# A change to a kernel

A Trainium2 kernel in raw Bass. Each change is traced through the code before it is run; then its result is given, and at the end why.

## The inputs

From the reference program:

~~~python
D_MODEL = 1024
BATCH = 1
SEQ = 256
DEPTH = 2
GRID_W = 64
CTX_LEN = 256
EPS = 1e-6
N_MOD = 6
HEAD_DIM = 64
N_Q_HEADS = 8
N_KV_HEADS = 2
Q_PER_KV = N_Q_HEADS // N_KV_HEADS
WINDOW = 128
ATTN_BLOCK = 128
BAND = 3 * ATTN_BLOCK
ROPE_BASE = 10000.0
FNET_GROUPS = 4
FNET_GROUP_DIM = 128
FNET_WIDTH = FNET_GROUPS * FNET_GROUP_DIM
HYENA_WIDTH = 512
HYENA_ORDER = 2
SHORT_CONV = 3
FILTER_EMB = 33
FILTER_BANDS = (FILTER_EMB - 1) // 2
FILTER_HIDDEN = 64
DECAY_TARGET = 1e-2
FAST_DECAY_PCT = 0.3
SLOW_DECAY_PCT = 1.5
ATTN_WIDTH = N_Q_HEADS * HEAD_DIM
KV_WIDTH = N_KV_HEADS * HEAD_DIM
N_BRANCHES = 3
Q_OFF = 0
K_OFF = Q_OFF + ATTN_WIDTH
V_OFF = K_OFF + KV_WIDTH
F_OFF = V_OFF + KV_WIDTH
H_OFF = F_OFF + FNET_WIDTH
G_OFF = H_OFF + (HYENA_ORDER + 1) * HYENA_WIDTH
IN_WIDTH = G_OFF + N_BRANCHES * D_MODEL
N_EXPERTS = 16
N_GROUPS = 4
EXPERTS_PER_GROUP = N_EXPERTS // N_GROUPS
TOP_K = 2
EXPERT_FF = 1024
EXPERT_BLOCK = 128
~~~

The reference program's inputs, by name, type and shape:

~~~text
x: float32 [1, 256, 1024]
c: float32 [1, 1024]
ctx: float32 [1, 256, 1024]
c_ctx: float32 [1024]
w_mod: float32 [2, 1024, 6144]
b_mod: float32 [2, 6144]
norm_mix: float32 [2, 1024]
norm_ffn: float32 [2, 1024]
w_in: float32 [2, 1024, 5888]
attn_sink: float32 [2, 8]
conv_w: float32 [2, 3, 1536]
conv_b: float32 [2, 1536]
filt_w1: float32 [2, 33, 64]
filt_b1: float32 [2, 64]
filt_freq: float32 [2, 64]
filt_w2: float32 [2, 64, 64]
filt_b2: float32 [2, 64]
filt_w3: float32 [2, 64, 2048]
hyena_bias: float32 [2, 2, 512]
w_branch_attn: float32 [2, 512, 1024]
w_branch_fnet: float32 [2, 512, 1024]
w_branch_hyena: float32 [2, 512, 1024]
w_out: float32 [2, 1024, 1024]
w_router: float32 [1024, 16]
b_router: float32 [16]
w_exp_gate: float32 [2, 16, 1024, 1024]
w_exp_up: float32 [2, 16, 1024, 1024]
w_exp_down: float32 [2, 16, 1024, 1024]
norm_final: float32 [1024]
~~~

## The kernel

This version passes the check below. Parts that the changes do not touch are left out, as marked.

~~~python
from contextlib import ExitStack
import concourse.bass as bass
from concourse import mybir
F32 = mybir.dt.float32
F32R = mybir.dt.float32r
I32 = mybir.dt.int32
ALU = mybir.AluOpType
ACT = mybir.ActivationFunctionType
AX = mybir.AxisListType
P = 128
D = 1024
KB = D // P
SEQ = 256
DEPTH = 2
# ... lines 15 to 26 left out
EARLY_BANK = 5
# ... lines 28 to 50 left out
def early_blocks(l):
    return [tb for tb in tokens_of(l) if l + 1 == DEPTH or tb in tokens_of(l + 1)]
GOT_EARLY = [1, 3]
GOT_LATE = [2, 3]
def first_chunk(l):
    T = tokens_of(l)
    out = [("row", 0), ("row", 1)]
    for tb in T:
# ... lines 59 to 67 left out
    T = tokens_of(l)
    S = list(range(len(T) // 2))
# ... lines 70 to 79 left out
        for tb in T:
            job("act", "in", l, c, tb)
        for tb in late_rows(l) if c == "x2" else ():
            for half in range(2):
                job("dve", "hT", l, 0, tb, half)
    for tb in T:
        job("act", "in", l, "q", tb)
    for tb in range(4):
        job("act", "in", l, "kv", tb)
    for tb in T:
        job("act", "in", l, "f", tb)
    for tb in range(4):
        job("act", "kT", l, tb)
    for tb in T:
# ... lines 94 to 117 left out
    for tb in T:
# ... lines 119 to 126 left out
    for tb in T:
# ... lines 128 to 152 left out
FILTER_STEPS = 8
# ... lines 154 to 176 left out
def hybrid_kernel(nc, A, out):
# ... lines 178 to 181 left out
    for l in range(DEPTH):
        for g in range(FILTER_STEPS if l else 0):
# ... lines 184 to 187 left out
    DONE = {n: i + 1 for i, n in enumerate(order)}
# ... lines 189 to 197 left out
    for l in range(DEPTH):
# ... lines 199 to 202 left out
        for br, (g, wb) in enumerate((("ga", "w_branch_attn"), ("gf", "w_branch_fnet"), ("gh", "w_branch_hyena"))):
# ... lines 204 to 222 left out
    SPLIT_NO = {key: i for i, (key, _) in enumerate(SPLIT)}
    ctx = ExitStack()
    with ctx:
        def sb(name, shape, dt=F32):
            return ctx.enter_context(nc.sbuf_tensor(name, shape, dt))
        def sem(name):
            return ctx.enter_context(nc.semaphore(name))
        bank = [ctx.enter_context(nc.psum_tensor(f"bank{i}", [P, 512], F32)) for i in range(8)]
# ... lines 231 to 235 left out
        hT = sb("hT", [P, KB, 512])
# ... lines 237 to 239 left out
        mixed = sb("mixed", [P, 7168])
# ... lines 241 to 252 left out
        def lent(a, n):
            return ring[:, M + a:M + a + n]
        z = lent(0, 6144).rearrange("p (t c n) -> p t c n", t=4, c=3)
        hT_flat = hT[:, :, :].rearrange("p k n -> p (k n)")
        filt_pm = [[lent(at, 2048).rearrange("p (s t n) -> p s t n", s=2, t=2) for at in (at0, at1)]
                   for at0, at1 in ((0, 3072), (8192, 10240))]
        filt_abs = [[[a.rearrange("p (t n) -> p t n", t=2) for a in two] for two in layer]
                    for layer in (((lent(8704, 1024), lent(2048, 1024)), (lent(9728, 1024), lent(5120, 1024))),
                                  ((hT_flat[:, 2048:3072], hT_flat[:, 0:1024]),
                                   (hT_flat[:, 3072:4096], hT_flat[:, 1024:2048])))]
        merged = lent(0, 4096).rearrange("p (t n) -> p t n", t=4)
        spectra = lent(6144, 5120).rearrange("p (o b n) -> p o b n", o=2, b=5)
        made_spectra = [spectra, mixed[:, 0:5120].rearrange("p (o b n) -> p o b n", o=2, b=5)]
        hstages = [lent(at, 1024).rearrange("p (i n) -> p i n", i=2) for at in (6144, 4096)]
        gate_buf = lent(8192, 4096).rearrange("p (t n) -> p t n", t=4)
        merge_tmp = lent(7168, 512)
        out_tmp = lent(7680, 512)
        hid = [a.rearrange("p (i n) -> p i n", i=4) for a in (lent(11264, 1024), mixed[:, 2560:3584])]
        pq = lent(11264, 1024).rearrange("p (i n) -> p i n", i=2)
        hy_bias = lent(11264, 1024).rearrange("p (o n) -> p o n", o=2)
        w3 = [mixed[:, at:at + 1024].rearrange("p (o n) -> p o n", o=2) for at in (0, 6144)]
        decay = [t.rearrange("p (i n) -> p i n", i=2) for t in (mixed[:, 1024:2048], work[:, 6144:7168])]
        feats = [mixed[0:33, 2304:2560], work[0:33, 7168:7424]]
# ... lines 276 to 282 stand in the diff
        scale_shift = work[:, 0:4096].rearrange("p (s j n) -> p s j n", s=2, j=2)
        A_bc, B_bc = scale_shift[:, :, 0, :], scale_shift[:, :, 1, :]
        G_bc = work[:, 4096:6144].rearrange("p (s n) -> p s n", s=2)
        unit_sums = {2: (work[:, 4096:6144], lent(6144, 2048)), 3: (work[:, 4096:6144], mixed[:, 3072:5120]),
                     4: (mixed[:, 3072:5120],), 5: (x[:, 2:4, :].rearrange("p t n -> p (t n)"),)}
        hrow = work[:, 6144:8192].rearrange("p (i n) -> p i n", i=2)
        h2row = [hrow[:, 0, :], hrow[:, 1, :], mixed[:, 4096:5120], mixed[:, 5120:6144]]
        four, four_d = work[:, 3072:4096], work[:, 5632:6016]
        P_buf = work[:, 0:3120].rearrange("p (i g n) -> p i g n", i=3, g=2)
# ... lines 292 to 297 left out
        conv_w = [mixed[:, at:at + 2048].rearrange("p (j n) -> p j n", j=4) for at in (5120, 3072)]
        qrow = work[:, 6144:8192].rearrange("p (t n) -> p t n", t=4)
        got_a = lent(0, 4096).rearrange("p (i n) -> p i n", i=4)
        got_b = lent(4096, 4096).rearrange("p (i n) -> p i n", i=4)
        qT = mixed[:, 0:2048].rearrange("p (j n) -> p j n", j=4)
        yhT = mixed[:, 0:2048].rearrange("p (j n) -> p j n", j=4)
        kT = mixed[:, 2048:2560]
        vrow = mixed[:, 2560:3072].rearrange("p (t n) -> p t n", t=4)
        yaT = mixed[:, 3072:5120].rearrange("p (j n) -> p j n", j=4)
        frow = mixed[:, 3072:5120].rearrange("p (t n) -> p t n", t=4)
        yfT = mixed[:, 5120:7168].rearrange("p (j n) -> p j n", j=4)
        branch_T = [yaT, yfT, yhT]
        xs = mixed[:, 0:2048].rearrange("p (i n) -> p i n", i=2)
        place = [mixed[:, at:at + 512].rearrange("p (t n) -> p t n", t=4) for at in (0, 3072)]
        slot_no = mixed[:, 512:640]
        silu = mixed[:, 4096:5120].rearrange("p (i n) -> p i n", i=2)
        hexp = mixed[:, 5120:6144].rearrange("p (i n) -> p i n", i=2)
# ... lines 315 to 329 left out
        final_w = mixed[:, 2048:3072]
        final_rows = mixed[:, 0:2048].rearrange("p (i n) -> p i n", i=2)
# ... lines 332 to 336 left out
        branch_lo = [parts(f"branch_lo{br}", [P, 4, 512], mixed_at + 4 * at) for br, at in enumerate((3072, 5120, 0))]
# ... lines 338 to 346 left out
        frows = mixed[0:3 * DEPTH, 3072:3072 + P].rearrange("p (h n) -> p h n", h=2)
        frow_id = mixed[0:3 * DEPTH, 3200:3200 + 3 * DEPTH]
# ... lines 349 to 353 left out
        rt = mixed[:, 6144:7168].rearrange("p (i n) -> p i n", i=16)
        rt4 = mixed[:, 640:768].rearrange("p (i n) -> p i n", i=8)
        rt1 = mixed[:, 768:800].rearrange("p (i n) -> p i n", i=8)
# ... lines 357 to 387 left out
        mm_done = sem("mm_done")
        act_took = sem("act_took")
        dve_took = sem("dve_took")
# ... lines 391 to 395 left out
        ab_loaded = sem("ab_loaded")
# ... lines 397 to 414 left out
        hT_high = sem("hT_high")
# ... lines 416 to 462 left out
        combined = sem("combined")
# ... lines 464 to 470 left out
        T_BEFORE = [0, 4]
# ... lines 472 to 475 left out
        def group_stage(g):
            at = 2048 if g else 4608
            return mixed[:, at:at + CH], mixed[:, at + CH:at + 2 * CH]
# ... lines 479 to 530 left out
        def _(sp):
# ... lines 532 to 535 left out
            def conv_weights(l, c):
                if c == 2:
                    sp.wait_ge(conv_done, 3 * T_BEFORE[l] + len(tokens_of(l)))
# ... lines 539 to 541 left out
            def conv_rows(l, c, s):
                i = 3 * T_BEFORE[l] + c * len(tokens_of(l)) + 2 * s
# ... lines 544 to 567 left out
            for l in range(DEPTH):
# ... lines 569 to 638 left out
                with sp.If(busiest > P):
                    sp.wait_ge(w_used, (l + 1) * PER_LAYER)
                    def load_all(e, done):
                        if done is not None:
                            sp.wait_ge(o["d"], done)
                        for c, (name, half) in enumerate(EXPERT_CHUNKS):
# ... lines 645 to 659 left out
        def _(pool):
# ... lines 661 to 711 left out
            for seq, loaded in ((0, ab_loaded), (1, ab_second)):
# ... lines 713 to 720 left out
            for l in range(DEPTH):
# ... lines 722 to 726 left out
                pool.wait_ge(conv_done, 3 * (T_BEFORE[l] + len(T)))
# ... lines 728 to 737 left out
                pool.wait_ge(y_ready, 2 * (T_BEFORE[l] + len(T)))
# ... lines 739 to 759 left out
                pool.dma_start(B_bc, rows_of(l, 3)).then_inc(ab_loaded, 16)
                pool.dma_start(A_bc, rows_of(l, 4)).then_inc(ab_loaded, 16)
                for k, tb in enumerate(T):
# ... lines 763 to 767 left out
                for b in range(2):
                    pool.wait_ge(h2_stored[b], 16 * (T_BEFORE[l] + len(T)) // 2)
# ... lines 770 to 777 left out
                pool.wait_ge(scattered, 16 * 2 * (T_BEFORE[l] + len(T)))
# ... lines 779 to 842 left out
                early = early_blocks(l)
                gather_outputs(early, len(early), GOT_EARLY[l])
                if l + 1 < DEPTH:
                    pool.dma_start(B_bc, rows_of(l + 1, 0)).then_inc(ab_loaded, 16)
                    pool.dma_start(A_bc, rows_of(l + 1, 1)).then_inc(ab_loaded, 16)
                    gather_outputs(late_rows(l + 1), len(T), GOT_LATE[l])
                    for tb in range(2):
                        pool.wait_ge(combined, tb + 1)
# ... lines 851 to 857 left out
        def _(act):
            took = [0]
            def take(name):
# ... lines 861 to 863 left out
                return bank[(DONE[name] - 1) % N_BANK]
# ... lines 865 to 867 left out
            for i, name in enumerate(("filt_b1", "filt_freq", "filt_b2")):
# ... lines 869 to 874 left out
            def squares(ph, tbs, ready):
                for k, tb in enumerate(tbs):
                    ready(k)
                    dump = [hrow[:, i, :] for i in range(2)]
                    if k >= len(dump):
                        act.wait_ge(squared, SQUARES[ph] + k + 1 - len(dump))
                    nc.scalar.activation(dump[k % len(dump)], x[:, tb, :], ACT.Square,
                                         accum_out=stat[:, 0, k:k + 1]).then_inc(squared, 1)
            def square_of(ph, k, tb, out):
                nc.scalar.activation(out, x[:, tb, :], ACT.Square, accum_out=stat[:, 0, k:k + 1]).then_inc(squared, 1)
            def root(ph, at, nt, n=0):
                act.wait_ge(var_ready, ROOTS[ph] + n + 1)
                nc.scalar.activation(stat[:, 2, at:at + nt], stat[:, 1, at:at + nt], ACT.Sqrt).then_inc(root_ready, 1)
# ... lines 888 to 905 left out
            def high_parts(l, tb, half, name, out_sem):
                act.wait_ge(mm_done, DONE[name])
                b = bank[(DONE[name] - 1) % N_BANK]
# ... lines 909 to 919 left out
            def weigh(l, tbs, v):
                act.wait_ge(got_ready, v)
                for tb in tbs:
                    k = tokens_of(l).index(tb)
                    act.wait_ge(got_loaded[k], 32 * (l + 1))
                    nc.scalar.activation(got_a[:, k, :], got_a[:, k, :], ACT.Copy, scale=w_tok[:, 0, k:k + 1])\
                        .then_inc(scaled, 1)
            def filter_step(l, g):
                if g < 2:
                    rows = slice(0, 64 if g == 0 else P)
                    act.wait_ge(sin_in, 2 * l + g + 1)
                    nc.scalar.activation(hid[l][rows, 2 + g, :], hid[l][rows, 0, :], ACT.Sin).then_inc(sin_out, 1)
                if g in (2, 3):
                    o = g - 2
                    for sign in (1, 0):
                        for tt in range(2):
                            act.wait_ge(dve_took, TAKEN[("f3", l, o, sign, tt)])
                            nc.scalar.activation(filt_abs[l][o][sign][:, tt, :], filt_pm[l][o][:, sign, tt, :], ACT.Abs)\
                                .then_inc(diff_abs, 1)
                if g in (5, 7):
                    o = g // 7
                    b = take(("fr", l, o))
                    nc.scalar.activation(rnorm[l][o], b[:, :], ACT.Copy).then_inc(act_took, 1)
            for kind, *what in OPENING:
                if kind == "filter":
                    filter_step(*what)
                    if what == [0, 4]:
                        squares(0, range(4), lambda k: act.wait_ge(x_loaded, 32))
                        root(0, 0, 4)
                    if what == [0, 5]:
                        for _ in split_high(("in", 0, "v")):
                            pass
# ... lines 952 to 960 stand in the diff
                for tb in T:
                    rows_high(tb)
                if late_rows(l):
                    weigh(l - 1, late_rows(l), GOT_LATE[l - 1])
                def late_square(tb):
                    act.wait_ge(combined, T_BEFORE[l - 1] + tb + 1)
                    square_of(2 * l, tb, tb, got_a[:, tb, :])
                hstage = hstages[l]
                i = 3 * T_BEFORE[l]
                if l == 0:
                    act.wait_ge(spec_stored[0], 16)
                for c, name in enumerate(("v", "x1", "x2")):
                    ahead = split_high(("in", l, ("x1", "x2", "q")[c]))
                    begin, end = (len(T) - 1, len(T)) if c == 0 else (0, len(T) // 2)
                    for k, tb in enumerate(T):
                        if k == begin:
                            for _ in range(3):
                                next(ahead)
                            if c == 0 and late_rows(l):
                                late_square(late_rows(l)[0])
                        if k == end:
                            next(ahead)
# ... lines 983 to 993 left out
                    if c == 0 and late_rows(l):
                        late_square(late_rows(l)[1])
                        root(2 * l, 2, 2, 1)
# ... lines 997 to 1000 left out
                for _ in range(3):
                    next(ahead)
# ... lines 1003 to 1010 left out
                next(ahead)
                ahead = split_high(("in", l, "f"))
                for _ in range(3):
                    next(ahead)
# ... lines 1015 to 1021 left out
                for _ in range(3):
                    next(ahead)
                act.wait_ge(conv_done, 3 * T_BEFORE[l] + 2 * len(T))
                for k, tb in enumerate(T):
                    if k == len(T) // 2:
                        next(ahead)
# ... lines 1028 to 1038 left out
                for s in range(len(T) // 2):
                    for g in range(5):
# ... lines 1041 to 1043 left out
                        if g > 0:
                            b = take(("fy", l, s, g - 1))
                            if g == 1:
                                act.wait_ge(conv_done, 3 * (T_BEFORE[l] + len(T)))
# ... lines 1048 to 1050 left out
                pb = NH // NKV * T_BEFORE[l]
# ... lines 1052 to 1095 left out
                for tb in T:
                    for half in range(2):
                        high_parts(l, tb, half, ("mT", l, tb, half), mT_high)
                    for _ in range(4 // len(T)):
                        next(ahead)
                for k, tb in enumerate(T):
                    act.wait_ge(dve_took, TAKEN[("o", l, 1, tb)])
                    square_of(2 * l + 1, k, tb, h2row[k])
                    root(2 * l + 1, k, 1, k)
# ... lines 1105 to 1131 left out
                def take_xs(e, par):
                    for half in range(2):
                        act.wait_ge(xt_mm, e * 2 + (2 * Lb + half + 1))
                        nc.scalar.activation(xsT_hi[:, par, 4 * half:4 * half + 4, :],
                                             bank[2 + half][:, :].rearrange("p (k n) -> p k n", k=4), ACT.Copy)\
                            .then_inc(xt_hi, 1)
                def gate(e):
                    act.wait_ge(w_used, ready_at(e, 3) + Wb)
                    if isinstance(e, int) and e == 0:
                        for b in range(2):
                            act.wait_ge(h2_stored[b], 16 * (T_BEFORE[l] + len(T)) // 2)
                    if not (isinstance(e, int) and e + Lb == 0):
                        act.wait_ge(h_done, e * 2 + 2 * Lb)
                    for n in range(2):
                        nc.scalar.activation(silu[:, n, :], bank[2 + 2 * n][:, :], ACT.Silu).then_inc(silu_done, 1)
                def expert(e, par):
                    for p in range(turns(e)):
# ... lines 1149 to 1154 left out
                        if p == min(9, turns(e) - 1):
                            for half in range(2):
                                act.wait_ge(ht_mm, e * 2 + (2 * Lb + half + 1))
                                nc.scalar.activation(hexpT_hi[:, par, 4 * half:4 * half + 4, :],
                                                     bank[6 + half][:, :].rearrange("p (k n) -> p k n", k=4), ACT.Copy)\
# ... lines 1160 to 1167 left out
                take_xs(0, 0)
                expert(0, 0)
                expert(1, 1)
                with act.Fori(1, NE // 2 - 1) as i:
                    expert(i * 2, 0)
                    expert(i * 2 + 1, 1)
                expert(NE - 2, 0)
                expert(NE - 1, 1)
                high(NE, 10)
# ... lines 1177 to 1182 stand in the diff
                with act.If(busiest > P):
                    with act.Fori(0, OVER_BLOCKS[l] * NE) as k:
                        act.wait_ge(o["xt"], k + 1)
                        for half in range(2):
                            t = nc.scalar.activation(over_xT[:, 4 * half:4 * half + 4, :],
                                                     bank[2 + half][:, :].rearrange("p (k n) -> p k n", k=4), ACT.Copy)
                        t.then_inc(o["xe"], 1)
                        act.wait_ge(o["gu"], k + 1)
                        for n in range(2):
                            t = nc.scalar.activation(silu[:, n, :], bank[2 + 2 * n][:, :], ACT.Silu)
                        t.then_inc(o["s"], 1)
                        act.wait_ge(o["ht"], k + 1)
                        for half in range(2):
                            t = nc.scalar.activation(over_hT[:, 4 * half:4 * half + 4, :],
                                                     bank[6 + half][:, :].rearrange("p (k n) -> p k n", k=4), ACT.Copy)
                        t.then_inc(o["he"], 1)
                    act.wait_ge(o["d"], OVER_BLOCKS[l] * NE)
                if l + 1 < DEPTH:
# ... lines 1201 to 1211 stand in the diff
                square_of(4, k, k, hrow[:, k, :])
                root(4, k, 1, k)
        @block.vector
        def _(dve):
            steps = [0]
            took = [0]
            def link(ins):
                steps[0] += 1
                ins.then_inc(dve_step, 1)
                dve.wait_ge(dve_step, steps[0])
            def take(name):
# ... lines 1223 to 1225 left out
                return bank[(DONE[name] - 1) % N_BANK]
            def TT(o, a, b, op):
                return nc.vector.tensor_tensor(o, a, b, op)
            def modulation(g):
# ... lines 1230 to 1236 left out
                ins = TT(rows, bank[MOD_BANK][:, :], rows, ALU.add)
# ... lines 1238 to 1243 left out
            def add_unit(l, br, kind, q):
# ... lines 1245 to 1250 left out
                    dve.wait_ge(c_ready, 1)
                if k == 0 and g > 2:
                    dve.wait_ge(mod_summed, g - 2)
                dve.wait_ge(loaded, v)
                for i, to in enumerate(unit_sums[g]):
                    by = c_act[:, k, i:i + 1]
                    if k == 0:
                        ins = nc.vector.tensor_scalar(to, src, by, None, ALU.mult)
                    else:
# ... lines 1260 to 1270 stand in the diff
                dve.wait_ge(dve_took, took[0])
                link(nc.vector.tensor_scalar(h1, h0, INV_2PI, MAGIC, ALU.mult, ALU.add))
                link(nc.vector.tensor_scalar(h1, h1, -MAGIC, None, ALU.add))
                for part in TWO_PI:
# ... lines 1275 to 1282 stand in the diff
                    nc.vector.tensor_scalar(hid[l][:, 2, :], hid[l][:, 3, :], side, None, ALU.mult).then_inc(hid_ready, 1)
            def taps(l, o):
                pm = filt_pm[l][o]
                dve.wait_ge(taps_loaded[l], 48)
                for sign in (1, 0):
                    for tt in range(2):
                        b = take(("f3", l, o, sign, tt))
                        TT(pm[:, sign, tt, :], b[:, :], decay[l][:, tt, :], ALU.mult).then_inc(dve_took, 1)
                        yield
                sizes = filt_abs[l][o]
# ... lines 1293 to 1301 left out
            def modulated(row, k, tb):
                link(nc.vector.scalar_tensor_tensor(out=row, in0=x[:, tb, :], scalar=stat[:, 3, k:k + 1],
                                                    in1=A_bc[:, tb // 2, :], op0=ALU.mult, op1=ALU.mult))
                TT(row, row, B_bc[:, tb // 2, :], ALU.add).then_inc(rows_ready, 1)
            def tap_spectra(l, o, beside=()):
                dve.wait_ge(act_took, TAKEN[("fr", l, o)])
                for k in range(5):
                    b = take(("fk", l, o, k))
                    TT(made_spectra[l][:, o, k, :], b[:, :], rnorm[l][o], ALU.mult).then_inc(dve_took, 1)
                    dve.wait_ge(dve_took, took[0])
                    for _ in beside:
                        break
            def filter_step(l, g):
                if g < 2:
                    hidden_layer(l, g)
                elif g in (2, 3):
                    for _ in taps(l, g - 2):
                        pass
                elif g in (4, 6):
                    tap_norm(l, g // 6)
                else:
                    tap_spectra(l, g // 7)
            def inverse_rms(ph, at, nt, n=0):
                cols = slice(at, at + nt)
                s0, s1, s2, s3, s4 = (stat[:, i, cols] for i in range(5))
                dve.wait_ge(squared, SQUARES[ph] + at + nt)
                nc.vector.tensor_scalar(s1, s0, 1.0 / D, EPS, ALU.mult, ALU.add).then_inc(var_ready, 1)
                dve.wait_ge(root_ready, ROOTS[ph] + n + 1)
                link(nc.vector.reciprocal(s3, s2))
                link(TT(s4, s3, s3, ALU.mult))
                link(TT(s4, s4, s1, ALU.mult))
                link(nc.vector.tensor_scalar(s4, s4, -0.5, 1.5, ALU.mult, ALU.add))
                link(TT(s3, s3, s4, ALU.mult))
# ... lines 1335 to 1340 left out
            def first_rows():
                yield
                dve.wait_ge(ab_loaded, 32)
                for tb in range(2):
                    modulated(hrow[:, tb, :], tb, tb)
# ... lines 1346 to 1352 left out
            for kind, *what in OPENING:
                if kind == "filter":
                    if what == [0, 5]:
                        inverse_rms(0, 0, 4)
# ... lines 1357 to 1359 left out
                    else:
                        filter_step(*what)
# ... lines 1362 to 1365 left out
            def low_parts(l, tb, half, name, lo, in_sem, v):
                b = take(name)
                dve.wait_ge(in_sem, v)
                TT(lo[:, tb, 4 * half:4 * half + 4, :], b[:, :].rearrange("p (k n) -> p k n", k=4),
                   hT_hi[:, 4 * half:4 * half + 4, tb * P:(tb + 1) * P].bitcast(F32), ALU.subtract).then_inc(dve_took, 1)
            def low_rows(l, tb):
                if l and tb < 2:
                    dve.wait_ge(x_stored[tb], 16)
                for half in range(2):
# ... lines 1375 to 1382 stand in the diff
                    if tb >= 2:
# ... lines 1384 to 1390 stand in the diff
                low_rows(l, T[-1])
            def late_norm(l, low):
                inverse_rms(2 * l, 2, 2, 1)
                for tb in late_rows(l):
                    next(low)
                    dve.wait_ge(mm_done, DONE[("hT", l, 0, tb - 2, 1)])
                    modulated(hrow[:, tb % 2, :], tb, tb)
            def combine_last(l, k, tb):
                dve.wait_ge(got_ready, GOT_EARLY[l])
# ... lines 1400 to 1402 left out
                nc.vector.scalar_tensor_tensor(out=x[:, tb, :], in0=got_b[:, k, :], scalar=w_tok[:, 1, k:k + 1],
                                               in1=x[:, tb, :], op0=ALU.mult, op1=ALU.add).then_inc(combined, 1)
                dve.wait_ge(combined, T_BEFORE[l] + k + 1)
            def combine(l, k, tb):
                dve.wait_ge(g_loaded, 16 * (2 * l + 2))
                dve.wait_ge(got_ready, GOT_EARLY[l] if tb in early_blocks(l) else GOT_LATE[l])
                dve.wait_ge(got_loaded[k], 32 * (l + 1))
                dve.wait_ge(scaled, T_BEFORE[l] + k + 1)
                ga, gb = got_a[:, k, :], got_b[:, k, :]
                link(nc.vector.scalar_tensor_tensor(out=gb, in0=gb, scalar=w_tok[:, 1, k:k + 1], in1=ga,
                                                    op0=ALU.mult, op1=ALU.add))
                link(TT(gb, gb, G_bc[:, tb // 2, :], ALU.mult))
                TT(x[:, tb, :], x[:, tb, :], gb, ALU.add).then_inc(combined, 1)
                dve.wait_ge(combined, T_BEFORE[l] + k + 1)
# ... lines 1417 to 1435 left out
            for l in range(DEPTH):
                T = tokens_of(l)
                nt = len(T)
                def convolve(c):
                    i = 3 * T_BEFORE[l] + c * nt
# ... lines 1441 to 1454 left out
                def turn_queries(beside=()):
                    for k in range(2):
# ... lines 1457 to 1459 left out
                        for _ in beside:
                            break
                    for _ in beside:
# ... lines 1463 to 1468 left out
                def steps_of(low, n):
                    for _ in range(n):
                        next(low)
                conv = convolve(0)
                low = split_low(("in", l, "x1"))
                if late_rows(l):
                    combine(l - 1, 2, 2)
                    steps_of(low, 3)
                    combine(l - 1, 3, 3)
# ... lines 1478 to 1482 left out
                    for _ in range(2):
                        next(conv)
# ... lines 1485 to 1489 left out
                    for _ in range(2):
                        steps_of(low, 2)
                        next(conv)
# ... lines 1493 to 1495 left out
                    next(conv)
# ... lines 1497 to 1499 left out
                    next(conv)
                else:
                    steps_of(low, 3)
                    next(conv)
                    steps_of(low, 1)
                    next(conv)
                    low = split_low(("in", l, "x2"))
                    for _ in conv:
                        next(low)
# ... lines 1509 to 1511 left out
                    for c, name in ((1, "q"), (2, "kv")):
                        conv = convolve(c)
                        low = split_low(("in", l, name))
                        for k in range(nt):
                            next(low)
                            if c == 2 and k == nt - 1:
                                next(ahead)
                            next(conv)
# ... lines 1520 to 1524 left out
                pb = NH // NKV * T_BEFORE[l]
# ... lines 1526 to 1562 left out
                for o in range(2):
                    for s in range(nt // 2):
                        for half in range(2):
# ... lines 1566 to 1580 left out
                            dve.wait_ge(spec_ready, 2 * (o * (nt // 2) + s) + half + 1 + 2 * T_BEFORE[l])
                    for s in range(nt // 2):
# ... lines 1583 to 1590 left out
                        dve.wait_ge(y_ready, 2 * T_BEFORE[l] + o * nt + 2 * (s + 1))
                for br in range(3):
                    for i in range(2):
                        add_unit(l, br, "first", i)
                    for q, _ in enumerate(split_low(("g", l, br, 1))):
# ... lines 1596 to 1605 left out
                    for q, _ in enumerate(split_low(("b", l, br))):
# ... lines 1607 to 1612 left out
                    for n in range(2):
                        if n and (l, br) == (0, 2):
                            modulation(4)
                        if n:
                            for _ in range(3):
                                next(low)
                        for tb in T:
                            if n and tb == 1:
                                next(low)
# ... lines 1622 to 1635 left out
                            else:
                                ins.then_inc(merged_ready, 1)
                                dve.wait_ge(merged_ready, 2 * T_BEFORE[l] + n * nt + T.index(tb) + 1)
                low = split_low(("o", l, 1))
                for tb in T:
                    for half in range(2):
                        low_parts(l, tb, half, ("mT", l, tb, half), mT_lo, mT_high, 2 * T_BEFORE[l] + 2 * tb + half + 1)
                    for _ in range(4 // nt):
                        next(low)
                dve.wait_ge(g_loaded, 16 * (2 * l + 1))
                dve.wait_ge(x_loaded, (64, 80)[l])
                for k, tb in enumerate(T):
# ... lines 1648 to 1653 left out
                    inverse_rms(2 * l + 1, k, 1, k)
                    if k == 0:
                        dve.wait_ge(ab_loaded, 32 * (2 * l + 2))
                    modulated(h2row[k], k, tb)
# ... lines 1658 to 1735 left out
                nc.vector.tensor_copy(idx_over[:, 0:1], bank[MOD_BANK][:, 0:1]).then_inc(second_idx, 1)
# ... lines 1737 to 1763 left out
                def gated(out, n):
                    if l + 1 < DEPTH:
                        return nc.vector.tensor_copy(out, bank[n][:, :])
                    return TT(out, bank[n][:, :], G_bc[:, 0, n * CH:(n + 1) * CH], ALU.mult)
# ... lines 1768 to 1773 left out
                def hidden(e):
# ... lines 1775 to 1778 left out
                    for n in range(2):
                        TT(hexp[:, n, :], bank[3 + 2 * n][:, :], silu[:, n, :], ALU.mult).then_inc(h_done, 1)
# ... lines 1781 to 1785 left out
                def low_xs(e, par):
                    for half in range(2):
                        low_of(bank[2 + half], xsT_hi, xsT_lo, half, par, xt_hi, xt_lo, e * 2 + (2 * Lb + half + 1))
                def expert(e, par, beside=()):
                    for p in range(turns(e)):
# ... lines 1791 to 1794 left out
                        for _ in beside:
# ... lines 1796 to 1800 left out
                        if p == min(9, turns(e) - 1):
                            for half in range(2):
                                low_of(bank[6 + half], hexpT_hi, hexpT_lo, half, par, ht_hi, ht_lo,
# ... lines 1804 to 1807 left out
                if l + 1 == DEPTH:
                    dve.wait_ge(g_loaded, 16 * (2 * l + 2))
                expert(0, 0, shares())
                for e in range(1, 4):
                    expert(e, e % 2)
                with dve.Fori(2, NE // 2 - 1) as i:
                    expert(i * 2, 0)
                    expert(i * 2 + 1, 1)
                expert(NE - 2, 0)
# ... lines 1817 to 1825 stand in the diff
                take_ys(NE - 1, 1)
                with dve.If(busiest > P):
                    dve.wait_ge(ys_stored[0], 8 * (Lb + NE))
                    with dve.Fori(0, OVER_BLOCKS[l] * NE) as k:
                        dve.wait_ge(o["s"], k + 1)
                        for n in range(2):
                            t = TT(hexp[:, n, :], bank[3 + 2 * n][:, :], silu[:, n, :], ALU.mult)
                        t.then_inc(o["h"], 1)
                        dve.wait_ge(o["d"], k + 1)
                        for n in range(2):
                            t = gated(ys[:, 0, n * CH:(n + 1) * CH], n)
# ... lines 1837 to 1843 stand in the diff
                    for _ in made:
# ... lines 1845 to 1855 stand in the diff
            dve.wait_ge(final_loaded, 16)
            for tb in range(2):
                inverse_rms(4, tb, 1, tb)
                nc.vector.scalar_tensor_tensor(out=final_rows[:, tb, :], in0=x[:, tb, :], scalar=stat[:, 3, tb:tb + 1],
                                               in1=final_w, op0=ALU.mult, op1=ALU.mult).then_inc(final_ready, 1)
        @block.tensor
        def _(pe):
            at = [0]
            def begin(*name):
# ... lines 1865 to 1870 left out
                return bank[i % N_BANK]
# ... lines 1872 to 1881 left out
            def modulation():
# ... lines 1883 to 1891 left out
                for j in range(4):
                    ins = nc.tensor.matmul(bank[MOD_BANK][32 * j:32 * (j + 1), :],
# ... lines 1894 to 1896 left out
            def sum_units(g):
# ... lines 1898 to 1900 left out
                for i, part in enumerate(unit_sums[g]):
                    by = picks[i] if n > 1 else ones[:, 0:2]
                    for j in range(4):
                        ins = nc.tensor.matmul(bank[MOD_BANK][32 * j:32 * j + 2, :], by, part[:, j * CH:(j + 1) * CH],
# ... lines 1905 to 1918 left out
            def tap_norm(l, o):
                pe.wait_ge(abs_ready, 4 * l + 2 * o + 2)
                b = begin("fn", l, o)
                for j in range(4):
                    for tt in range(2):
                        ins = mm(b[:, j:j + 1], filt_abs[l][o][1][:, tt, j * P:(j + 1) * P], ones[:, 0:1], tt == 0, tt == 1)
                ins.then_inc(mm_done, 1)
            def tap_spectra(l, o):
                for k, (blk, sign) in enumerate(((FR0, 0), (FR1, 0), (FIZ, 1), (FI1, 1), (FRN, 0))):
# ... lines 1928 to 1933 left out
                        ins = mm(b[:, :], dft[:, tt, blk, :], filt_pm[l][o][:, sign, tt, :], tt == 0, tt == 1)
                    ins.then_inc(mm_done, 1)
            def filter_step(l, g):
                if g == 0:
                    pe.wait_ge(filt_loaded[l], 64)
                    b = begin("fl", l, 1)
                    if l:
                        b = bank[EARLY_BANK]
                    mm(b[0:64, 0:SEQ], w1[l], feats[l], True, True).then_inc(mm_done, 1)
# ... lines 1943 to 1948 stand in the diff
                elif g in (4, 6):
                    if l == 0 and g == 4:
                        pe.wait_ge(const_loaded, 16)
                    tap_norm(l, g // 6)
                else:
                    tap_spectra(l, g // 7)
            pe.wait_ge(fcol_loaded, 16 * 7)
            b = begin("fc")
            mm(b[:, 0:3 * DEPTH], frows.rearrange("p h n -> p (h n)"), frow_id, True, True).then_inc(mm_done, 1)
            for kind, *what in OPENING:
                if kind == "unit":
                    modulation()
                elif kind == "filter":
                    filter_step(*what)
            pe.wait_ge(small_loaded, N_SMALL)
            for l in range(DEPTH):
# ... lines 1965 to 1994 left out
                def project(key, names, tbs, lo=hT_lo, ready=None):
                    n0 = 4 * SPLIT_NO[key]
                    if ready is None:
                        banks = []
                        for q in range(4):
                            pe.wait_ge(split_lo, n0 + q + 1)
                            for k, tb in enumerate(tbs):
# ... lines 2002 to 2015 left out
                for kind, tb in first_chunk(l):
                    if kind == "row":
                        turn_row(0, tb, tb, hrow[:, tb % 2, :])
                    else:
                        project(("in", l, "v"), [("in", l, "v", tb)], [tb], ready=lambda tb: ("hT", l, 0, tb, 1))
                for c in ("x1", "x2", "q", "kv", "f"):
# ... lines 2022 to 2025 left out
                    if c == "x2":
                        for tb in late_rows(l):
                            turn_row(0, tb, tb, hrow[:, tb % 2, :])
# ... lines 2029 to 2064 left out
                pb = NH // NKV * T_BEFORE[l]
                pe.wait_ge(act_took, TAKEN[("qT", l, T[-1])])
                for i in range(len(pairs) + 3):
                    if i < len(pairs):
# ... lines 2069 to 2071 left out
                        for g, b in enumerate(both):
# ... lines 2073 to 2081 left out
                    if i >= 3:
# ... lines 2083 to 2086 left out
                        for n, k in enumerate(kb):
# ... lines 2088 to 2093 left out
                pe.wait_ge(conv_done, 3 * (T_BEFORE[l] + nt))
                for o in range(2):
                    for s in range(nt // 2):
                        if o:
                            pe.wait_ge(y_ready, 2 * T_BEFORE[l] + 2 * (s + 1))
# ... lines 2099 to 2103 left out
                    for s in range(nt // 2):
                        for tt in range(2):
                            b = begin("c", l, o, s, tt)
                            if tt == 0:
                                keep_busy(b, 8 if nt == 2 else 0)
                                pe.wait_ge(spec_ready, 2 * T_BEFORE[l] + 2 * (o * (nt // 2) + s + 1))
# ... lines 2110 to 2112 left out
                for k, tb in enumerate(T):
                    pe.wait_ge(y_ready, 2 * T_BEFORE[l] + nt + k + 1)
# ... lines 2115 to 2117 left out
                for br in range(3):
# ... lines 2119 to 2121 left out
                    for n in range(2):
                        banks = []
                        for q in range(4):
# ... lines 2125 to 2128 left out
                            for k, tb in enumerate(T):
# ... lines 2130 to 2141 left out
                for k, tb in enumerate(T):
                    pe.wait_ge(merged_ready, 2 * T_BEFORE[l] + nt + k + 1)
# ... lines 2144 to 2186 left out
                def turn_xs(e, par):
# ... lines 2188 to 2192 left out
                    for half in range(2):
                        turn(bank[2 + half], xs[:, par, half * 512:(half + 1) * 512], 4).then_inc(xt_mm, 1)
                def place_first():
                    keep_busy(bank[2], 1)
                    pe.wait_ge(placed, 2 * l + 1)
                    for half in range(2):
                        if half:
                            pe.wait_ge(placed, 2 * l + 2)
                            for k in range(nt):
                                ins = mm(bank[MOD_BANK][:, 0:1], place[1][:, k, :], tok_no[:, k:k + 1], k == 0, k == nt - 1)
                            ins.then_inc(second_mm, 1)
                        for j in range(4):
                            for k in range(nt):
                                kk = 4 * half + j
                                ins = mm(bank[2 + half][:, j * P:(j + 1) * P], h2row[k][:, kk * P:(kk + 1) * P],
# ... lines 2208 to 2223 left out
                def gate_up(e, par):
                    pe.wait_ge(xt_lo, e * 2 + (2 * Lb + 2))
                    for p in range(8):
                        up = p // 4
                        product((bank[2 + up], bank[4 + up]), xsT_hi, xsT_lo, e, p, par)
                def down(e, par, part):
# ... lines 2230 to 2232 left out
                    for p in (8 + 2 * part, 9 + 2 * part):
                        product((bank[0], bank[1]), hexpT_hi, hexpT_lo, e + 1, p, par)
                def turn_h(e):
                    for half in range(2):
# ... lines 2237 to 2239 left out
                        turn(bank[6 + half], hexp[:, half, :], 4).then_inc(ht_mm, 1)
# ... lines 2241 to 2244 left out
                def expert(e, par, last=False):
# ... lines 2246 to 2248 left out
                    if not last:
                        turn_xs(e + 1, 1 - par)
                    elif l + 1 < DEPTH:
                        filter_step(l + 1, 0)
                    down(e - 1, 1 - par, 1)
                expert(1, 1)
                with pe.Fori(0, NE // 2 - 2) as i:
                    expert(i * 2 + 2, 0)
                    expert(i * 2 + 3, 1)
# ... lines 2258 to 2263 stand in the diff
                busiest = pe.value_load(most[0:1, 0:1], min_val=0, max_val=512)
                pe.wait_ge(ys_took, 2 * (Lb + NE))
                with pe.If(busiest > P):
                    with pe.Fori(0, OVER_BLOCKS[l] * NE) as k:
                        pe.wait_ge(o["xs"], k * 16 + 16)
                        for half in range(2):
                            t = turn(bank[2 + half], xs[:, 0, half * 512:(half + 1) * 512], 4)
                        t.then_inc(o["xt"], 1)
                        pe.wait_ge(o["xe"], k + 1)
                        pe.wait_ge(o["w"], k * 96 + 96)
                        for c in range(4):
                            for kk in range(KB):
                                t = mm(bank[2 + c][:, :], over_xT[:, kk, :], slot(c)[:, kk, :], kk == 0, kk == KB - 1)
                        t.then_inc(o["gu"], 1)
                        pe.wait_ge(o["h"], k + 1)
                        for half in range(2):
                            t = turn(bank[6 + half], hexp[:, half, :], 4)
                        t.then_inc(o["ht"], 1)
                        pe.wait_ge(o["he"], k + 1)
                        for n in range(2):
                            for kk in range(KB):
                                t = mm(bank[n][:, :], over_hT[:, kk, :], slot(4 + n)[:, kk, :], kk == 0, kk == KB - 1)
# ... lines 2286 to 2292 stand in the diff
        'w_branch_fnet', 'w_branch_hyena', 'w_out', 'w_router', 'b_router', 'w_exp_gate', 'w_exp_up', 'w_exp_down',
        'norm_final']
def _constants():
    import math
    import numpy as np
    f32 = np.float32
    p = np.arange(128)
    const = np.zeros((128, C_END), f32)
    const[:, C_ID:C_ID + 128] = np.eye(128)
# ... lines 2302 to 2374 left out
~~~

## The check

Each version is built for the chip and then run in the instruction-level simulator with its race detector on. The run must end, and the outputs must be finite and agree with the reference within bounds. A version can fail by a data race, a semaphore race, a deadlock, NaN or inf, wrong values, a read of memory that it has not written, or a refusal by the build. The simulator fills memory that was never written with NaN and refuses most reads of bytes that still belong to an earlier tile. The race detector takes semaphore waits and drains, with what follows from them, as order. Queue order serves between TensorE's matmuls and transposes, except in the row-tile case below; on another engine it does not order a compute instruction's write after an earlier compute instruction's read, whatever the distance. It also counts as data races, when nothing orders them, two engines on one PSUM bank and 32-partition quadrant, reads included; two matmuls from different row tiles of one tiling mode into one bank and quadrant; and two Pool instructions in which different Q7 cores both read or both write the same 16 partitions, the cores being counted from each operand's start partition. A wait on an engine's compute instruction covers its earlier compute instructions. Most reads of SBUF or PSUM bytes last written under another tensor's name are refused, padding included.

## Change 1, to the kernel above

~~~diff
--- before.py
+++ after.py
@@ -276,7 +276,7 @@
         w1 = [mixed[0:33, 2048:2112], work[0:33, 7424:7488]]
         w2 = [mixed[0:64, 2112:2240], work[0:64, 7488:7616]]
         norm_at = [[filt_abs[l][o][0][:, 0, :].rearrange("p (j n) -> p j n", j=4) for o in range(2)] for l in range(DEPTH)]
-        rnorm = [[filt_abs[0][0][0][:, 1, :], mixed[:, 2560:3072]], [filt_abs[1][o][0][:, 1, :] for o in range(2)]]
+        rnorm = [[filt_abs[0][0][0][:, 1, :], mixed[:, 2560:3072]], [filt_abs[1][0][0][:, 1, :], lent(0, 512)]]
         rcol = [mixed[:, at:at + 8].rearrange("p (o j) -> p o j", o=2) for at in (3300, 5120)]
         zero_i = mixed[:, 2240:2240 + ROWS_PER_PART].bitcast(I32)
         zeros = mixed[0:4, 5632:5632 + 3 * HY]
@@ -952,9 +952,6 @@
             for l in range(DEPTH):
                 T = tokens_of(l)
                 Lb = NE * l
-                if l:
-                    squares(2 * l, range(2), lambda k: act.wait_ge(combined, T_BEFORE[l - 1] + k + 1))
-                    root(2 * l, 0, 2)
                 def rows_high(tb):
                     for half in range(2):
                         high_parts(l, tb, half, ("hT", l, 0, tb, half), hT_high)
@@ -1177,6 +1174,7 @@
                 high(NE, 11)
                 if l + 1 < DEPTH:
                     filter_step(l + 1, 0)
+                    filter_step(l + 1, 1)
                 o = over[l]
                 act.wait_ge(dve_took, TAKEN[("tot", l)])
                 busiest = act.value_load(most[0:1, 0:1], min_val=0, max_val=512)
@@ -1201,11 +1199,13 @@
                     act.wait_ge(lo_done, (l + 1) * PER_LAYER)
                     for _ in split_high(("in", l + 1, "v")):
                         pass
-                    for g in (1, 2, 3):
+                    for g in (2, 3):
                         filter_step(l + 1, g)
-                    for i, tb in enumerate(early_blocks(l)):
-                        weigh(l, [tb], GOT_EARLY[l])
-                        filter_step(l + 1, 5 + 2 * i)
+                    weigh(l, early_blocks(l), GOT_EARLY[l])
+                    filter_step(l + 1, 5)
+                    squares(2 * (l + 1), range(2), lambda k: act.wait_ge(combined, T_BEFORE[l] + k + 1))
+                    root(2 * (l + 1), 0, 2)
+                    filter_step(l + 1, 7)
             nc.scalar.activation(c_raw[:, 0, 0:1], c_raw[:, 1, 0:1], ACT.Sqrt)
             for k in range(2):
                 act.wait_ge(combined, T_BEFORE[1] + k + 1)
@@ -1260,11 +1260,11 @@
                         dve.wait_ge(unit_added, ADDED[u - 1] - len(unit_sums[g]) + i + 1)
                         ins = nc.vector.scalar_tensor_tensor(out=to, in0=src, scalar=by, in1=to, op0=ALU.mult, op1=ALU.add)
                     ins.then_inc(unit_added, 1)
-            def hidden_layer(l, n, beside=None):
+            def hidden_layer(l, n):
                 rows = slice(0, 64 if n == 0 else P)
                 b = take(("fl", l, n + 1))
-                if l and n == 0:
-                    b = bank[EARLY_BANK]
+                if l:
+                    b = bank[EARLY_BANK - n]
                 h0, h1 = hid[l][rows, 0, :], hid[l][rows, 1, :]
                 nc.vector.tensor_scalar(h0, b[rows, 0:SEQ], fcol[rows, l, 2 * n:2 * n + 1], fcol[rows, l, 1:2],
                                         ALU.add, ALU.mult).then_inc(dve_took, 1)
@@ -1275,8 +1275,6 @@
                     link(nc.vector.scalar_tensor_tensor(out=h0, in0=h1, scalar=-part, in1=h0, op0=ALU.mult,
                                                         op1=ALU.add))
                 nc.vector.tensor_scalar(h0, h0, PI, -PI, ALU.min, ALU.max).then_inc(sin_in, 1)
-                if beside:
-                    beside()
                 dve.wait_ge(sin_out, 2 * l + n + 1)
                 if n:
                     link(nc.vector.memset(hid[l][64:P, 3, 0:1], 0.0))
@@ -1375,8 +1373,6 @@
                     low_parts(l, tb, half, ("hT", l, 0, tb, half), hT_lo, hT_high, 8 * l + 2 * tb + half + 1)
             def first_norm(l):
                 ph = 2 * l
-                if l:
-                    inverse_rms(ph, 0, 2)
                 dve.wait_ge(ab_loaded, 32 * (ph + 1))
                 T = tokens_of(l)
                 for tb in T:
@@ -1384,7 +1380,7 @@
                         dve.wait_ge(mm_done, DONE[("hT", l, 0, tb - 2, 1)])
                     if l == 0 and tb == 2:
                         dve.wait_ge(ab_second, 32)
-                    if l or tb >= 2:
+                    if tb >= 2:
                         modulated(hrow[:, tb % 2, :], tb, tb)
                     if tb:
                         low_rows(l, tb - 1)
@@ -1817,9 +1813,11 @@
                 expert(NE - 1, 1)
                 take_ys(NE - 2, 0)
                 low(NE, 10)
+                if l + 1 < DEPTH:
+                    filter_step(l + 1, 0)
                 low(NE, 11)
                 if l + 1 < DEPTH:
-                    filter_step(l + 1, 0)
+                    filter_step(l + 1, 1)
                 o = over[l]
                 dve.wait_ge(dve_took, TAKEN[("tot", l)])
                 busiest = dve.value_load(most[0:1, 0:1], min_val=0, max_val=512)
@@ -1837,7 +1835,6 @@
                         t.then_inc(o["ys"], 1)
                 if l + 1 < DEPTH:
                     low = split_low(("in", l + 1, "v"))
-                    hidden_layer(l + 1, 1, lambda: next(low))
                     made = taps(l + 1, 0)
                     for _ in low:
                         next(made)
@@ -1845,11 +1842,15 @@
                         pass
                     filter_step(l + 1, 3)
                     filter_step(l + 1, 4)
-                    combine(l, 0, T[0])
+                    for k in range(2):
+                        combine(l, k, T[k])
                     filter_step(l + 1, 5)
-                    combine(l, 1, T[1])
                     filter_step(l + 1, 6)
+                    inverse_rms(2 * (l + 1), 0, 2)
+                    dve.wait_ge(ab_loaded, 32 * (2 * (l + 1) + 1))
+                    modulated(hrow[:, 0, :], 0, 0)
                     filter_step(l + 1, 7)
+                    modulated(hrow[:, 1, :], 1, 1)
                 else:
                     for k, tb in enumerate(T):
                         combine_last(l, k, tb)
@@ -1943,6 +1944,8 @@
                 elif g == 1:
                     pe.wait_ge(sin_out, 2 * l + 1)
                     b = begin("fl", l, 2)
+                    if l:
+                        b = bank[EARLY_BANK - 1]
                     mm(b[:, 0:SEQ], w2[l], hid[l][0:64, 2, :], True, True).then_inc(mm_done, 1)
                 elif g in (2, 3):
                     taps(l, g - 2)
@@ -2258,6 +2261,8 @@
                 expert(NE - 2, 0)
                 expert(NE - 1, 1, last=True)
                 down(NE - 1, 1, 0)
+                if l + 1 < DEPTH:
+                    filter_step(l + 1, 1)
                 down(NE - 1, 1, 1)
                 o = over[l]
                 pe.wait_ge(dve_took, TAKEN[("tot", l)])
@@ -2286,7 +2291,7 @@
                         t.then_inc(o["d"], 1)
                     pe.wait_ge(o["ys"], OVER_BLOCKS[l] * NE)
                 if l + 1 < DEPTH:
-                    for g in range(1, FILTER_STEPS):
+                    for g in range(2, FILTER_STEPS):
                         filter_step(l + 1, g)
 _INS = ['x', 'c', 'ctx', 'c_ctx', 'w_mod', 'b_mod', 'norm_mix', 'norm_ffn', 'w_in', 'attn_sink', 'conv_w', 'conv_b',
         'filt_w1', 'filt_b1', 'filt_freq', 'filt_w2', 'filt_b2', 'filt_w3', 'hyena_bias', 'w_branch_attn',
~~~

### Trace

1. Hunks, in order.
- `rnorm[1][1]`: hT_flat 3584:4096 becomes `lent(0, 512)`.
- Act layer head: `squares`/`root` for phase 2 removed.
- Act expert tail: `filter_step(l + 1, 1)` added before the `over` part.
- Act layer end: steps 2, 3, both `weigh`, 5, `squares` and `root` of phase 2, then 7.
- DVE `hidden_layer`: `beside` dropped; layer 1 reads bank 5 for n=0, bank 4 for n=1.
- DVE `first_norm`: `inverse_rms` and `modulated` dropped for layer 1.
- DVE expert tail: step 0 between `low(NE,10)` and `low(NE,11)`, step 1 after.
- DVE layer end: hidden layer removed; two combines, step 5, 6, `inverse_rms`, `ab_loaded` wait, row 0, step 7, row 1.
- PE: step 1 writes bank 4, sits between the last two `down` parts, and the later loop starts at 2.

2. Bank 4. It held gate output: Act reads `bank[2 + 2 * n]`, so 2 and 4; DVE reads 3 and 5. Can PE overwrite bank 4 before Act's Silu of expert 15 has read it? PE first does `pe.wait_ge(sin_out, 2 * l + 1)`, here with layer number 1, so 3. The third `sin_out` is Act's Sin of step 0, issued after `expert(NE - 1, 1)` and its `gate`. A wait on an engine's compute instruction covers its earlier compute instructions. DVE's read uses `EARLY_BANK - n`: 5, then 4, matching PE's bank 5 and bank 4. The two `down` parts use banks 0 and 1 only, so the accumulation there is not cleared; the Trainium skill keeps the written-bits clear within one bank and quadrant.

3. Bank 4 afterwards. The overflow branch writes `bank[2 + c]`, c=2, which is bank 4, and the later filter jobs rotate through the banks. PE has `pe.wait_ge(ys_took, 2 * (Lb + NE))` = 32 outside the If. The last increments come from DVE's `take_ys(NE - 1, 1)`, issued after DVE's step 1, so DVE's bank 4 read is covered. Closed.

4. Cycle among three engines at the tail.
- PE: fl1 in expert 15; down(15, part 0) with products 8, 9; fl2; products 10, 11.
- Act: high 10, high 11, Sin 0 (waits `sin_in` 3), Sin 1 (waits 4).
- DVE: take_ys(14), low 10, step 0 (waits `sin_out` 3), low 11, step 1 (waits fl2, then `sin_out` 4).

Could high 11 depend on product 10? Then Sin 0 would never come, since product 10 stands behind fl2, which waits for Sin 0. The slot count of the split buffers is in lines left out. With two or more slots high 11 needs only product 9, which is ahead of fl2. Could high 11 need low 11, which now stands behind `sin_out` 3? A low subtracts a high from the raw weight, so it follows its own high, not the reverse. With two slots it could need low 9 at most, already issued. Product 9 needs low 9, the transposed hidden rows of expert 15 and free banks, all earlier on DVE. No printed line makes a cycle; the slot count stays a residue.

5. Counts. Only fl2 of the `begin` jobs moved, and it still follows fl1 directly; `down` is not a `begin` job in the printed lines, so `mm_done` order is fl1, fl2, f3. DVE takes fl1 then fl2. `sin_in` and `sin_out` go 3, 4.

6. hid[1] is mixed 2560:3584. Step 1 now fills quarters 2 and 3 before `take_ys(15)` and the overflow branch. Do those clobber it? xs is 0:2048, silu 4096:5120, hexp 5120:6144; place[1] (3072:3584) is read by `place_first` long before. `ys` is declared in omitted lines, but quarter 2 (rows 0:64) already had to survive the same span before this change. Rows 64:128 and quarter 3 are the new part; no printed buffer live there overlaps. w2[1] lies in work 7488:7616; `filt_loaded[l]` 64 was awaited in step 0, ahead of this matmul.

7. Within hidden layer 1: DVE writes h0 again after `dve.wait_ge(sin_out, 3)`, so Sin 0's read is over. PE reads hid[0:64,2]; DVE's later write of hid[:,2,:] follows its take of fl2. Closed.

8. Generators. `split_low` yields four times: layer 0 uses `steps_of(low, 3)` and `steps_of(low, 1)`, and Act takes three plus one. Now `for _ in low: next(made)` makes four calls rather than three; `taps` has four yields in its 2 by 2 loop. The fourth call stops at the fourth yield and `for _ in made` finishes. No StopIteration. Act runs the whole `split_high` of v before step 2, and f3 needs only `hid_ready`, `taps_loaded` and banks.

9. Order at the layer end. DVE's two combines need `scaled` 1 and 2; Act now issues both `weigh` before step 5, so no wait for fr. DVE step 5 needs Act step 5, which stands before `squares`. `squares` needs `combined` 1 and 2, both issued before DVE step 5. Act's `root` needs `var_ready`, issued by `inverse_rms` after DVE step 6; step 6 needs PE's fn and `abs_ready`, and Act step 3 is past. DVE step 7 waits Act step 7, which follows `root`. No cycle. The phase 2 square and root counts keep their place ahead of the late ones.

10. Square dumps overwrite hrow: work 6144:7168 (decay[1]) and 7168:8192 (feats, w1, w2). Act has waited `combined`, after DVE's taps and after DVE had taken fl1 and fl2, so DVE and PE reads are done. DVE's `modulated` overwrites the dumps only after `squared` and `root_ready`.

11. A_bc and B_bc: `32 * (2 * (l + 1) + 1)` is 96, the same value as `32 * (ph + 1)` with ph=2. Pool issues that pair after the early gather; the gather does not sit behind `modulated`. Its later `combined` waits are met before this wait.

12. Row 0 is ready before DVE step 7. PE can thus transpose it and Act can write hT_hi while DVE still multiplies by rnorm[1][1]. Does anything DVE reads then lie in hT? The old rnorm[1][1] did; the new one does not. rnorm[1][0], hT_flat 2560:3072, is last read in DVE step 5. norm_at[1][1] and the filt_abs blocks are read by PE before turn_row, and Act's `rows_high` waits that `mm_done`.

13. The new bytes, lent 0:512, are the first half of got_a[:,0,:]. Act writes them in step 7 after `combined` 2, so combine 0's read is over. The late gather goes to k=2 and 3, lent 2048:4096 in `got_a` and 6144:8192 in `got_b`. filt_pm[1] is lent 8192 upward. The next user is z[:,0,0,:], which DVE's `convolve(0)` writes from the drained rows of v: their matmul needs `("hT", l, 0, tb, 1)` taken by DVE, in `low_rows` after step 7. So the overwrite follows all five reads. Act writes all 512 columns before DVE reads, through `act_took`.

14. `first_norm(1)` now skips `modulated` for tb 0 and 1, both made earlier in that order, so `rows_ready` counts match; `low_rows` keeps its `x_stored` wait. `squares` for layer 1 runs once, at the end of layer 0; layer 0's own stays in the opening.

15. Weighing: the riskiest access is rnorm[1][1] over got_a and z, closed by `combined` and by the hT take. The residue is the split-buffer depth of step 4 and the unseen placement of `ys`. No fault is found; the forecast is that it passes.

Verdict before the run: it passes the check (chance of passing: 82 in 100).

### Result

The version passed the check.

## Why change 1 passed

A near version failed with a data race:

~~~text
RaceCondition: Single-core race (core 0)
WRITE(hT_hi_57) without proper synchronization with prior op READ(hT) which is DVE instruction #1012, but this WRITE is only synchronized with DVE instructions through #1008.
Prior Instruction I-5390 : DVE TensorTensor wait:S[mm_done]>=292 out=[dt.float32@mixed_set+4608:[[7168, 128], [1, 512]]] in=[dt.float32@bank4_set:[[512, 128], [1, 512]], dt.float32@hT_set+3584:[[4096, 128], [1, 512]]] op=AluOpType.mult  update:S[dve_took]++1
[cut]
~~~

From that version to this one:

~~~diff
--- before.py
+++ after.py
@@ -277,5 +277,5 @@
         w2 = [mixed[0:64, 2112:2240], work[0:64, 7488:7616]]
         norm_at = [[filt_abs[l][o][0][:, 0, :].rearrange("p (j n) -> p j n", j=4) for o in range(2)] for l in range(DEPTH)]
-        rnorm = [[filt_abs[0][0][0][:, 1, :], mixed[:, 2560:3072]], [filt_abs[1][o][0][:, 1, :] for o in range(2)]]
+        rnorm = [[filt_abs[0][0][0][:, 1, :], mixed[:, 2560:3072]], [filt_abs[1][0][0][:, 1, :], lent(0, 512)]]
         rcol = [mixed[:, at:at + 8].rearrange("p (o j) -> p o j", o=2) for at in (3300, 5120)]
         zero_i = mixed[:, 2240:2240 + ROWS_PER_PART].bitcast(I32)
~~~

The place most easily broken is `rnorm[1][1]`. DVE now issues `modulated(hrow[:, 0, :], 0, 0)` before `filter_step(l + 1, 7)`, so row 0 can be transposed and Act can write `hT_hi` while DVE still multiplies the last spectra.

In the near version `rnorm[1][1]` was `filt_abs[1][1][0][:, 1, :]`, that is `hT_flat[:, 3584:4096]`. The message shows this read: `in1` is `hT_set+3584`, `out` is `mixed_set+4608`, which is `made_spectra[1][:, 1, 4, :]`, the fifth product (0 + 1·2560 + 4·512 = 2560 + 2048 = 4608). It is DVE #1012, and the `hT_hi` write was ordered only through #1008. The rule is the message's and the check's: another engine's write needs semaphore order after an earlier read.

The line `[filt_abs[1][0][0][:, 1, :], lent(0, 512)]` takes those reads out of `hT`. Its old data, `got_a[:, 0, :]`, is finished once Act has waited for `combined` 2 in `squares`, before step 7.

In the passing kernel before the change, `first_norm(1)` made row 0 after all of step 7, so the old `hT` address was protected by that order.

On a chip. No chip run of this version is shown, and a pass in the simulator leaves that open.

The trace in hindsight. The forecast was right. Steps 12 and 13 decided it: the early row, "The old rnorm[1][1] did; the new one does not", and the lifetime of the lent bytes. Step 4 left the slot depth of the split buffers open, and step 6 the place of `ys`; the pass settles both for the simulator. Steps 3, 5, 9, 12 and 13 also rested in part on left-out lines: where `ys_took` is raised, the job order, DVE's body of `tap_norm`, and the body of DVE's `convolve`, which writes `z`.

To carry over. When a row is produced earlier than the last work of a previous phase, list every operand that this work still reads and check whether the consumers of the row overwrite those bytes; where an operand is moved away, check both the old and the next user of its new bytes.
